# A change to a kernel

A Trainium2 kernel in raw Bass. Each change is traced through the code before it is run; then its result is given, and at the end why.

## The inputs

From the reference program:

~~~python
D_MODEL = 1024
BATCH = 1
SEQ = 1024
DEPTH = 1
D_MIX = 2 * D_MODEL
D_CONV = D_MIX // 2
D_LRU = D_MIX - D_CONV
CONV_GROUPS = 8
LRU_HEADS = 8
LRU_HEAD_DIM = D_LRU // LRU_HEADS
CONV_KERNEL = 31
SHORT_CONV = 4
LRU_C = 8.0
D_IN = 3 * D_CONV + 2 * D_LRU
EPS = 1e-6
GRID_W = 64
CTX_LEN = 256
N_MIXERS = 2
M_HEADS = 4
M_DV = D_MODEL // M_HEADS
M_DK = M_DV // 2
M_CHUNK = 128
M_PROJ = 2 * M_HEADS * M_DK + 2 * M_HEADS * M_DV + 4 * M_HEADS
F_GROUPS = 8
F_GROUP_DIM = D_MODEL // F_GROUPS
FFN_DIM = 2816
CONV_W = 3
_drawn_inputs = setup_inputs
def setup_inputs(seed=0):
    out = dict(first_inputs(seed))
    for name, value in second_inputs(seed + 1).items():
        if name != "x":
            out[name + "_2"] = value
    return out
def setup_inputs(seed=0):
    import zlib
    import numpy as np
    out = dict(_drawn_inputs(seed))
    spreads = {}
    factors = {'dw_b': 3.961,
     'cln_b': 6.651,
     'pw2_b': 3.675,
     'br': 8.0,
     'bi': 5.924,
     'ffn_conv_b_2': 7.823}
    for name, (base, spread) in spreads.items():
        noise = np.random.default_rng([zlib.crc32(name.encode()), seed]).standard_normal(out[name].shape)
        drawn = base * np.exp(spread * noise) if base else spread * noise
        out[name] = __import__('jax').numpy.asarray(drawn.astype(out[name].dtype))
    for name, factor in factors.items():
        out[name] = (out[name] * factor).astype(out[name].dtype)
    return out
~~~

## The kernel

This version passes the check below. Parts that the changes do not touch are left out, as marked.

~~~python
from contextlib import ExitStack
import concourse.bass as bass
from concourse import mybir
F32 = mybir.dt.float32
F32R = mybir.dt.float32r
ALU = mybir.AluOpType
ACT = mybir.ActivationFunctionType
ds = bass.ds
P = 128
EPS = 1e-6
BIG = 1e30
GRID = 64
def block_pair_kernel(nc, A, out):
    x, ctx = A["x"][0], A["ctx_2"][0]
    SEQ, D = x.shape
    CTX = ctx.shape[0]
    KD = D // P
    NT = SEQ // P
    NC = CTX // P
    TAPS = A["dw_w"].shape[1]
# ... lines 21 to 23 left out
    HEADS, DK, DV = 4, P, D // 4
    ALL = CTX + SEQ
    NCH = ALL // P
    HQ = HEADS * DK
    MP = A["m_in_w_2"].shape[2]
    GATE_ROW = MP - 4 * HEADS
    LRU_C = 8.0
    LOG1P_TERMS = 9
    VW = DV + 1
# ... lines 33 to 42 left out
    proj_d = dram("proj_d", [MP, ALL])
    lf_d = dram("lf_d", [2 * HEADS, ALL])
    rows_d = dram("rows_d", [5 * 2 * HEADS, ALL])
    h_d = dram("h_d", [2, SEQ, D])
    act_d = dram("act_d", [FFN, SEQ])
    stage_rows, col, fill = [], {}, [0]
# ... lines 49 to 51 left out
        col[name] = fill[0]
# ... lines 53 to 73 left out
    with ExitStack() as ctxs:
        def sb(name, shape, dt=F32):
            return ctxs.enter_context(nc.sbuf_tensor(name, shape, dt))
# ... lines 77 to 80 left out
        def share(total, *events):
            at_count = 0
            for name, n in events:
                shared[name] = (total, at_count)
                at_count += n
        share("x_high", ("xh_L1", KD), ("xh_G1", KD), ("xh_G2", KD), ("xh_G3", KD), ("xh_c", KD), ("xh_r", NT), ("xh_G6", KD), ("xh_G7", KF))
        share("x_low", ("xl_L1", KD), ("xl_G1", KD), ("xl_G2", KD), ("xl_G3", KD), ("xl_c", KD), ("xl_Gx", KD), ("xl_r", NT), ("xl_G6", KD), ("xl_G7", KF))
# ... lines 88 to 103 stand in the diff
        XL = sb("XL", [P, KD, SEQ], F32R)
        XCH = sb("XCH", [P, KD, CTX], F32R)
        XCL = sb("XCL", [P, KD, CTX], F32R)
        raw = [sb(f"raw{s}", [P, KD, P]) for s in range(2)]
        wh = [sb(f"wh{s}", [P, KD, P], F32R) for s in range(2)]
        wl = [sb(f"wl{s}", [P, KD, P], F32R) for s in range(2)]
        B1 = sb("B1", [P, KD, SEQ])
        B2 = sb("B2", [P, KD, SEQ])
        VP = SEQ + 32
        LP = SEQ + 4
        SCR = sb("SCR", [P, VP + LP + 5 * SEQ])
# ... lines 115 to 117 left out
        ident = sb("ident", [P, P])
        avg = sb("avg", [P, P])
        mask = [sb(f"mask{d}", [P, P]) for d in range(2)]
        CA = sb("CA", [P, KD, 4])
        MOD = sb("MOD", [P, 3 * KD])
        ADA = sb("ADA", [P, 6 * KD, 2])
        SC = sb("SC", [P, 9, KD])
        eps = sb("eps", [P, 1])
        small = sb("small", [P, 6, 16])
        mprev = sb("mprev", [36, NCH])
        PJc = sb("PJc", [P, NJ])
# ... lines 129 to 135 stand in the diff
        T = [SCR[:, 0:SEQ], SCR[:, VP:VP + SEQ]] + [SCR[:, VP + LP + SEQ * n:VP + LP + SEQ * (n + 1)] for n in range(5)]
        LS = T[0][:, 0:5 * 2 * HEADS * ALL // P].rearrange("p (q w) -> p q w", q=5)
        b2 = B2[:].rearrange("p k t -> p (k t)")
        b1 = B1[:].rearrange("p k t -> p (k t)")
        ls_t, sg_t, vc_t, th_t, cs_t = (b2[:, n * D:(n + 1) * D] for n in range(3, 8))
        ada_t = b2[:, 0:3 * D].rearrange("p (k n) -> p k n", k=KD)
# ... lines 142 to 147 stand in the diff
            return PV[:, col[name]:col[name] + n]
        RF, RI, RB, RM, RZ, RO = (b2[0:36, ALL * n:ALL * (n + 1)] for n in range(6))
# ... lines 150 to 164 stand in the diff
        gates_in = ev("gate_weights_landed")
        class Product:
            unit, tile = 0, 0
# ... lines 168 to 175 left out
        GcG, Gc = Product(1), Product(3 * HQ // P)
        GxG, Gx = Product(1), Product(GATE_ROW // P)
        G5 = Product(KD)
# ... lines 179 to 184 left out
        class Chain:
            def __init__(self, eng, name):
                self.eng, self.sem, self.base, self.i, self.n, self.k = eng, ev(name), 0, 0, 0, 0
            def loop(self, i, n):
                self.base, self.i, self.n, self.k = self.base + self.k, i, n, 0
            def done(self, times):
                assert self.k == self.n, (self.k, self.n)
                self.base, self.i, self.n, self.k = self.base + self.n * times, 0, 0, 0
            def sig(self, ins):
                self.k += 1
                ins.then_inc(self.sem, 1)
            def wait(self, back=0):
                self.eng.wait_ge(self.sem, self.i * self.n + (self.base + self.k - back))
            def link(self, ins):
                self.sig(ins)
# ... lines 200 to 205 stand in the diff
            def unit(U, slot, src, kc=KD, counted=False):
                sp.wait_ge(lo_done, U + 1)
                if counted:
                    sp.sem_inc(ev("sp_passed"), 1)
                sp.dma_start(raw[slot][:, 0:kc, :], src).then_inc(landed[slot], 16)
            def token_load(i, s, src):
# ... lines 212 to 214 left out
                sp.dma_start(T[1 + s], src).then_inc(ev(f"tok_in{s}"), 16)
            for name in BEGIN_AT_ONE:
                sp.sem_inc(ev(name), 1)
            sp.wait_ge(*at("stage_zero", 1))
            for t, r, n, src in stage_rows:
                sp.dma_start(SCR[r:r + n, t * P:(t + 1) * P], src).then_inc(ev("stage_in"), 16)
# ... lines 221 to 236 left out
            def l1_unit(j, pos):
                U = 6 * j + pos
                slot = pos % 2
# ... lines 240 to 322 left out
            W = ALL // 16
# ... lines 324 to 330 left out
            sp.dma_start(RI[0:HEADS, :], proj_d[GATE_ROW:GATE_ROW + HEADS, :]).then_inc(ev("rows_in"), 16)
            sp.dma_start(UN[0][32:32 + HEADS, :], proj_d[GATE_ROW + 2 * HEADS:GATE_ROW + 3 * HEADS, :]).then_inc(ev("rows_in"), 16)
# ... lines 333 to 341 left out
            unit(Gx.U + Gx.n - 1, 1, cols_of(m_in_w, 0, KD, (Gx.n - 1) * P))
            unit(G5.U, 0, cols_of(m_out_w, 0, KD, 0))
            proj_store(Gx.n - 2 + Gc.n + 2, 0, (Gx.n - 2) * P, CTX, ALL)
# ... lines 345 to 389 stand in the diff
            unit(G5.U + KD - 1, 1, cols_of(m_out_w, 0, KD, (KD - 1) * P))
            unit(G6.U, 0, cols_of(up_w, 0, KD, FFN))
            for s in range(2):
                sp.wait_ge(*at(f"x2_out{s}", 16 * KD // 2))
            sp.wait_ge(*at("read_free", NT))
# ... lines 395 to 398 left out
            def act_store(j):
                sp.wait_ge(*at("act_sb", j + 1))
                sp.dma_start(act_d[ds(P * j, P), :], T[2]).then_inc(ev("act_out"), 16)
# ... lines 402 to 429 left out
        def _(pool):
            step = Chain(pool, "pool_step")
            tt = nc.gpsimd.tensor_tensor
# ... lines 433 to 504 left out
            with pool.Fori(0, KD // 2) as i:
                for s in range(2):
# ... lines 507 to 509 left out
                    tt(T[4], T[4], T[3], ALU.add).then_inc(ev("ssq_ok"), 1)
                    tt(T[6], T[6], T[5], ALU.add).then_inc(ev("ssq_ok"), 1)
            low_tiles(GcG)
# ... lines 513 to 530 stand in the diff
            nc.gpsimd.memset(T[5], 0.0).then_inc(ev("xssq_zero"), 1)
            with pool.Fori(0, KD // 2) as i:
                for s in range(2):
# ... lines 534 to 536 left out
                    tt(T[4], T[4], T[3], ALU.add).then_inc(ev("yssq_ok"), 1)
            low_tiles(G6)
            for g in range(len(down)):
                last = g == len(down) - 1
# ... lines 541 to 551 left out
        def _(act):
# ... lines 553 to 691 left out
            with act.Fori(0, KD // 2) as i:
                for s in range(2):
# ... lines 694 to 698 left out
                    f(T[3], x1, ACT.Square).then_inc(ev("sq1"), 1)
                    f(T[5], x1, ACT.Square, scale=pcol("final_g", t)).then_inc(ev("sq_ok"), 1)
# ... lines 701 to 703 left out
            for k in range(KD):
                f(XCH[:, k, :], cn[:, k, :], ACT.Identity, scale=SC[:, 4, k:k + 1], bias=ADA[:, k, 1:2]).then_inc(ev("xh_c"), 1)
            act.wait_ge(*at("stat1_ps2", 1))
# ... lines 707 to 723 stand in the diff
                    one(0, 0, g.U + 3, PS[g.T % 2], taken[g.T % 2], (g.U + 1, 0))
            proj_tiles(GcG, 0, CTX, lambda t: pcol("gate_b"))
            proj_tiles(Gc, 1, CTX, lambda t: pcol("m_in_b", t + HEADS))
            proj_tiles(GxG, 1 + Gc.n, SEQ, lambda t: pcol("gate_b"))
# ... lines 728 to 773 stand in the diff
                    t = 2 * i + s
                    b = (G5.T + s) % 2
                    act.wait_ge(unit_used, 2 * i + (G5.U + s + 3))
                    f(B1[:, ds(t, 1), :].rearrange("p a t -> p (a t)"), PS[b][:], ACT.Copy).then_inc(ev("y_sb"), 1)
                    act.wait_ge(*at("yssq_ok", t + 1))
                    f(T[3], PS[b][:], ACT.Square).then_inc(ev("ysq_ok"), 1)
                    act.wait_ge(*at("y_sb", t + 1))
                    act.wait_ge(*at("ysq_ok", t + 1))
                    act.sem_inc(taken[b], 1)
            act.wait_ge(*at("stat2_ps", 1))
            f(T[6], PS[2][:], ACT.Sqrt, bias=eps[:]).then_inc(ev("n2_sd"), 1)
# ... lines 785 to 838 left out
        def _(pe):
            mm = nc.tensor.matmul
# ... lines 841 to 874 left out
            def token(i, s, both=True):
# ... lines 876 to 883 left out
                for k in range(KD):
                    last = nc.tensor.transpose(PS[2 + s][:, k * P:(k + 1) * P], T[3 + s][:, k * P:(k + 1) * P], ident[:])
# ... lines 886 to 894 left out
            for q in range(6):
                pe.wait_ge(*at(f"mod_in{q % 2}", 16 * (q // 2 + 1)))
                w = B2[:, 4 * (q % 2):4 * (q % 2) + 4, :].rearrange("p a (b n) -> p (a b) n", n=4 * P)
                for c in range(4):
                    for k in range(KD):
                        last = mm(PS[3][:, 8 * q + 2 * c:8 * q + 2 * c + 2], w[:, k, c * P:(c + 1) * P], CA[:, k, 0:2],
                                  start=(k == 0), stop=(k == KD - 1))
                last.then_inc(ev("mod_used"), 1)
            def ada(j, half):
                pe.wait_ge(*at("ada_in", 32 * j + 16 * (half + 1)))
                for c in range(3):
                    for k in range(KD):
                        last = mm(PS[3][:, 512 * half + 2 * c:512 * half + 2 * c + 2], ada_t[:, k, c * P:(c + 1) * P], CA[:, k, 2:4],
# ... lines 908 to 910 left out
            with pe.Fori(0, KD) as j:
# ... lines 912 to 918 left out
                for c, ps in enumerate((PS[2], PS[3])):
                    for n, (W, Y) in enumerate(((wh[0], xsH), (wl[0], xsH), (wh[0], xsL))):
                        for h in range(0, SEQ, 512):
                            last = mm(ps[:, h:h + 512], W[:, c, :], Y[:, h:h + 512], start=(n == 0), stop=(n == 2))
# ... lines 923 to 942 left out
            pe.wait_ge(*at("ada_sb", KD))
# ... lines 944 to 951 left out
            pe.wait_ge(*at("xl_c", KD))
            for g in (GcG, Gc):
                tiles(g, X=(XCH, XCL), n=CTX)
# ... lines 955 to 1011 stand in the diff
            stat(PS[2], T[4], "stat2_ps")
            pe.wait_ge(*at("xssq_ok", KD))
            stat(PS[3], T[5], "stat3_ps")
# ... lines 1015 to 1022 left out
            for t in range(NT):
                if t >= 2:
                    pe.wait_ge(*at("fin_sb", t - 1))
                for k in range(KD):
                    last = nc.tensor.transpose(PS[t % 2][:, k * P:(k + 1) * P], B1[:, k, t * P:(t + 1) * P], ident[:])
                last.then_inc(ev("out_ps"), 1)
        @block.vector
        def _(dve):
# ... lines 1031 to 1191 left out
            def g3(t, s, i, ps, tk):
                row = B2[:, ds(t, 1), :].rearrange("p a t -> p (a t)")
# ... lines 1194 to 1251 left out
            for q in range(5):
                reverse(UN[q], RQ[q])
            dve.sem_inc(ev("rows_sb"), 1)
# ... lines 1255 to 1325 stand in the diff
            for k in range(KD):
                dve.wait_ge(*at("y_sb", KD))
                step.link(V.tensor_tensor(B1[:, k, :], B1[:, k, :], T[6], ALU.mult))
                dve.wait_ge(*at(f"x2_in{k % 2}", 16 * (k // 2 + 1)))
                stt(out=B2[:, k, :], in0=B1[:, k, :], scalar=SC[:, 6, k:k + 1], in1=T[k % 2], op0=ALU.mult, op1=ALU.add).then_inc(ev("x3_sb"), 1)
# ... lines 1331 to 1333 left out
            dve.sem_inc(ev("n2_done"), 1)
# ... lines 1335 to 1367 left out
            for g, (k0, kc) in enumerate(down):
# ... lines 1369 to 1372 left out
                def down_evac(t, s, i, ps, tk, g=g):
                    row = B1[:, ds(t, 1), :].rearrange("p a t -> p (a t)")
                    ins = V.tensor_copy(row, ps[:]) if g == 0 else V.tensor_tensor(row, ps[:], row, ALU.add)
# ... lines 1376 to 1404 left out
~~~

## The check

Each version is built for the chip and then run in the instruction-level simulator with its race detector on. The run must end, and the outputs must be finite and agree with the reference within bounds. A version can fail by a data race, a semaphore race, a deadlock, NaN or inf, wrong values, a read of memory that it has not written, or a refusal by the build. The simulator fills memory that was never written with NaN and refuses most reads of bytes that still belong to an earlier tile.

## Change 1, to the kernel above

~~~diff
--- before.py
+++ after.py
@@ -88,16 +88,20 @@
         share("dve_stage", *((n, 1) for n in ("stage_zero", "pv", "pj", "mod_ok", "sc_ok", "var_ok", "n1_ms", "x1_used", "lf_sb", "rows_sb", "rec_zero", "n2_done")))
         share("pe_stage", *((n, 1) for n in ("stage_ps", "mean_ps", "var_ps", "stat1_ps", "stat1_ps2", "stat2_ps", "stat3_ps", "stat4_ps")))
         share("act_stage", *((n, 1) for n in ("lam_e", "ln_sd", "n1_sd1", "n1_sd2", "f_e", "n2_sd", "n3_sd", "n4_sd")))
+        for a, b, n in (("xsh", "w_ok", KD), ("xsl", "va_ok", KD), ("i_ok", "kw_ok", KD), ("r_ok", "t_ps", KD), ("th_ok", "e_ok", KD),
+                        ("m2", "q2_ok", KD), ("mult_ok", "d_ok", KD), ("lx_sb", "s_ps", KD), ("ls_sb", "den_ps", KD), ("a_ok", "num_ps", KD),
+                        ("rms0", "gate_ok", NT // 2 + 1), ("rms1", "hs_ok", NT // 2 + 1)):
+            share(f"{a}_then_{b}", (a, n), (b, 0))
         share("pool_stage", ("msum_zero", 1), ("pads_zero", 2), ("xssq_zero", 1))
         def ev(name):
             name = shared.get(name, (name, 0))[0]
             if name not in sems:
                 sems[name] = sem(name)
             return sems[name]
-        BEGIN_AT_ONE = ("ada_used", "cs_free0", "cs_free1", "res_free0", "res_free1", "read_free", "msum_ok", "num_ps", "xs_ok",
+        BEGIN_AT_ONE = ("ada_used", "cs_free0", "cs_free1", "res_free0", "res_free1", "read_free", "msum_ok", "xs_ok",
                         "ri_ps", "lru_out", "lru_y", "vpad_ok", "cs_out", "proj_out0", "proj_out1", "h_out0", "h_out1",
                         "ffn_conv", "ffn_silu", "act_sb", "xT_sb0", "xT_sb1", "xnT_sb0", "xnT_sb1", "xnT_pe0", "xnT_pe1",
-                        "xT_out0", "xT_out1", "cs_sb", "ada_sb", "p_ok", "num_free", "yT_ok", "act_out", "bx")
+                        "xT_out0", "xT_out1", "cs_sb", "ada_sb", "p_ok", "num_free", "yT_free0", "yT_free1", "act_out", "bx", "h_sb0", "h_sb1")
         def at(name, n):
             return ev(name), n + (1 if name in BEGIN_AT_ONE else shared.get(name, (name, 0))[1])
         XH = sb("XH", [P, KD, SEQ], F32R)
@@ -129,7 +133,7 @@
         PJd = sb("PJd", [P, NJ])
         PJa = sb("PJa", [P, NJ])
         lam4 = sb("lam4", [P, 4, KD])
-        cols = [sb(f"cols{d}", [P, 24]) for d in range(2)]
+        rec_t = [sb(f"rec{d}", [P, HEADS]) for d in range(2)]
         PS = [ctxs.enter_context(nc.psum_tensor(f"PS{b}", [P, SEQ], F32)) for b in range(4)]
         vpad = SCR[:, 0:VP]
         lxpad = SCR[:, VP:VP + LP]
@@ -142,6 +146,7 @@
         xsH = XCH[:].rearrange("p k t -> p (k t)")[:, 0:SEQ]
         xsL = XCL[:].rearrange("p k t -> p (k t)")[:, 0:SEQ]
         xs_t, r_t, i_t, a_t, msum_t = T[2:7]
+        HN = T[4:6]
         def pcol(name, k=0):
             return PV[:, ds(k + col[name], 1)]
         def pvec(name, n):
@@ -150,15 +155,33 @@
         UN = [b1[0:36, 2 * D + ALL * n:2 * D + ALL * (n + 1)] for n in range(4)] + [RB]
         RQ = [RI, RF, RO, RZ, RM]
         M = []
-        for flat in (b1, b2):
-            off, m = 0, {}
-            for name, n, k in (("q", HQ, HEADS), ("k", HQ, HEADS), ("v", D, D // P), ("M", HQ, HEADS), ("U", HQ, HEADS),
-                               ("kw", HQ, HEADS), ("va", HEADS * VW, HEADS), ("q2", HQ, HEADS), ("p", HQ, HEADS),
-                               ("h", D, HEADS), ("C", HEADS * VW, HEADS)):
-                m[name] = flat[:, off:off + n].rearrange("p (k n) -> p k n", k=k)
-                off += n
-            m["rows"] = flat[0:3 * HEADS, off:off + P]
+        for d, flat in enumerate((b1, b2)):
+            m = {}
+            def take(buf, off, *parts):
+                for name, n, k in parts:
+                    m[name] = buf[:, off:off + n].rearrange("p (k n) -> p k n", k=k)
+                    off += n
+                return off
+            loaded = [("q", HQ, HEADS), ("k", HQ, HEADS), ("v", D, D // P), ("U", HQ, HEADS), ("M", HQ, HEADS)]
+            n_loaded = sum(n for _, n, _ in loaded)
+            m["slots"] = []
+            for slot, (buf, off) in enumerate(((flat, 0), (SCR, d * n_loaded))):
+                end = take(buf, off, *loaded)
+                m["slots"].append({name: m[name] for name, _, _ in loaded} | {
+                    "qkv": buf[:, off:off + 2 * HQ + D].rearrange("p (k n) -> p k n", n=P),
+                    "kv": buf[:, off + HQ:off + 2 * HQ + D].rearrange("p (k n) -> p k n", n=P),
+                    "UM": buf[:, off + 2 * HQ + D:end].rearrange("p (k n) -> p k n", n=P)})
+            end = take(flat, n_loaded, ("kw", HQ, HEADS), ("va", HEADS * VW, HEADS), ("q2", HQ, HEADS), ("p", HQ, HEADS),
+                       ("h", D, HEADS), ("C", HEADS * VW, HEADS))
             M.append(m)
+        NCOL = 3 * 2 * HEADS
+        COLS = b1[:, end:end + NCH * NCOL].rearrange("p (c n) -> p c n", n=NCOL)
+        ECOL = b2[:, end:end + NCH * 4 * HEADS].rearrange("p (c n) -> p c n", n=4 * HEADS)
+        ROWS = b2[0:NCOL, n_loaded + HQ:n_loaded + HQ + ALL]
+        def chunk_of(n, d):
+            if isinstance(n, int):
+                return n if d == 0 else (NC - 1 - n if n < NC else NC + NCH - 1 - n)
+            return n if d == 0 else n * -1 + (NC + NCH - 1)
         landed = [sem("landed0"), sem("landed1")]
         hi_done, lo_done, unit_used = sem("hi_done"), sem("lo_done"), sem("unit_used")
         taken = [sem("psum_taken0"), sem("psum_taken1")]
@@ -200,6 +223,28 @@
                 self.wait()
         def bc(a, n):
             return a.rearrange("p (h o) -> p h o", o=1).to_broadcast([a.shape[0], a.shape[1], n])
+        def recurrence(eng, prepare, heads, step=None, steps=0):
+            def pair(k, at4, seq, seq_next, more=True):
+                nxt = at4 + 1
+                if more:
+                    prepare(k + nxt // 4, nxt % 4 // 2, nxt % 2, seq_next)
+                heads(k, at4 // 2, at4 % 2, seq)
+            assert NC == 2 and NT % 2 == 0
+            prepare(0, 0, 0, False)
+            for u in range(4):
+                pair(0, u, False, u == 3)
+            with eng.Fori(0, NT // 2 - 1) as i:
+                if step:
+                    step.loop(i, steps)
+                for u in range(4):
+                    pair(i + 1, u, True, True)
+            if step:
+                step.done(NT // 2 - 1)
+            for u in range(4):
+                pair(NCH // 2 - 1, u, True, True, u < 3)
+        def indices(k, slot, d):
+            n, x = 2 * k + slot, 4 * k + (2 * slot + d)
+            return n, x, n + -NC, x + -2 * NC
         block = ctxs.enter_context(nc.Block())
         @block.sync
         def _(sp):
@@ -345,45 +390,53 @@
             proj_store(Gx.n - 1 + Gc.n + 2, 1, (Gx.n - 1) * P, CTX, ALL)
             sp.wait_ge(*at("rows_sb", 1))
             for q, (f, b) in enumerate(zip(RQ, UN)):
-                sp.dma_start(rows_d[q * 2 * HEADS:q * 2 * HEADS + HEADS, :], f[0:HEADS, :]).then_inc(ev("rows_out"), 16)
-                sp.dma_start(rows_d[q * 2 * HEADS + HEADS:(q + 1) * 2 * HEADS, :], b[32:32 + HEADS, :]).then_inc(ev("rows_out"), 16)
+                for d, r in enumerate((f[0:HEADS, :], b[32:32 + HEADS, :])):
+                    row = (2 * q + d) * HEADS if q < 3 else NCOL + (2 * d + q - 3) * HEADS
+                    sp.dma_start(rows_d[row:row + HEADS, :], r).then_inc(ev("rows_out"), 16)
             sp.wait_ge(*at("rows_out", 16 * 10))
             for s in range(2):
                 sp.wait_ge(*at(f"proj_out{s}", 16 * (1 + (Gc.n + Gx.n) // 2)))
-            def chunk_load(n, d, c, first=False, outputs=True):
-                m = M[d]
-                if not first:
-                    sp.wait_ge(*at(f"chunk_free{d}", n))
-                def load(dst, src, name="chunk_in"):
-                    sp.dma_start(dst, src).then_inc(ev(f"{name}{d}"), 16)
-                for dst, r0, k in ((m["k"], HQ, HEADS), (m["v"], 2 * HQ, D // P)):
-                    load(dst, proj_d[r0:r0 + k * P, :].rearrange("(h p) t -> p h t", p=P)[:, :, ds(c, P)])
-                for q in range(3):
-                    r = q * 2 * HEADS + d * HEADS
-                    load(m["rows"][q * HEADS:(q + 1) * HEADS, :], rows_d[r:r + HEADS, ds(c, P)])
-                for q, dst in ((3, m["U"]), (4, m["M"])):
-                    r = q * 2 * HEADS + d * HEADS
-                    load(dst, rows_d[r:r + HEADS, ds(c, P)].rearrange("(o h) t -> o h t", o=1).to_broadcast([P, HEADS, P]))
-                if outputs:
-                    load(m["q"], proj_d[0:HQ, :].rearrange("(h p) t -> p h t", p=P)[:, :, ds(c, P)], "q_in")
-            for j in range(NC):
-                chunk_load(j, 0, j * P, j == 0, False)
-                chunk_load(j, 1, (NC - 1 - j) * P, j == 0, False)
-            with sp.Fori(0, NT) as j:
-                chunk_load(j + NC, 0, j * P + CTX)
-                chunk_load(j + NC, 1, j * (-P) + (ALL - P))
+            sp.dma_start(ROWS, rows_d[0:NCOL, :]).then_inc(ev("gate_rows_in"), 16)
+            def chunk_load(n, d, slot, outputs=True):
+                m = M[d]["slots"][slot]
+                if not isinstance(n, int) or n >= 2:
+                    sp.wait_ge(*at(f"chunk_free{d}", n + -1))
+                c = chunk_of(n, d) * P
+                r0 = 0 if outputs else HQ
+                sp.dma_start(m["qkv" if outputs else "kv"],
+                             proj_d[r0:2 * HQ + D, :].rearrange("(h p) t -> p h t", p=P)[:, :, ds(c, P)]).then_inc(ev(f"chunk_in{d}{slot}"), 16)
+                r = NCOL + 2 * HEADS * d
+                sp.dma_start(m["UM"], rows_d[r:r + 2 * HEADS, ds(c, P)].rearrange("(o h) t -> o h t", o=1)
+                             .to_broadcast([P, 2 * HEADS, P])).then_inc(ev(f"chunk_in{d}{slot}"), 16)
+            def h_store(j, d):
+                sp.wait_ge(*at(f"h_sb{d}", j + 1))
+                sp.dma_start(h_d[d][ds((chunk_of(j + NC, d) + -NC) * P, P), :], M[d]["h"].rearrange("p h e -> p (h e)")).then_inc(ev(f"h_out{d}"), 16)
+            for n in range(4):
                 for d in range(2):
-                    sp.wait_ge(*at(f"h_sb{d}", j + 1))
-                    t = j * P if d == 0 else j * (-P) + (SEQ - P)
-                    sp.dma_start(h_d[d][ds(t, P), :], M[d]["h"].rearrange("p h e -> p (h e)")).then_inc(ev(f"h_out{d}"), 16)
+                    chunk_load(n, d, n % 2, n >= NC)
+            with sp.Fori(0, NT // 2 - 1) as i:
+                for u in range(2):
+                    for d in range(2):
+                        h_store(2 * i + u, d)
+                        chunk_load(2 * i + (u + NC + 2), d, u)
+            for j in range(NT - 2, NT):
+                for d in range(2):
+                    h_store(j, d)
+            def read_load(c, s, free=None):
+                o = T[s].rearrange("p (k t) -> p k t", k=KD)
+                for d, B in enumerate((B1, B2)):
+                    sp.dma_start(B[:, ds(c, 1), :], h_d[d].rearrange("(c p) e -> p c e", p=P)[:, ds(c, 1), :]).then_inc(ev(f"h_in{s}"), 16)
+                if free is not None:
+                    sp.wait_ge(*at("read_free", free))
+                sp.dma_start(o, proj_d[GATE_ROW - D:GATE_ROW, :].rearrange("(k p) t -> p k t", p=P)[:, :, ds(P * c + CTX, P)]).then_inc(ev(f"o_in{s}"), 16)
             for d in range(2):
                 sp.wait_ge(*at(f"h_out{d}", 16 * NT))
-            with sp.Fori(0, NT) as c:
-                sp.wait_ge(*at("read_free", c))
-                sp.dma_start(T[0], h_d[0][ds(P * c, P), :]).then_inc(ev("read_in"), 16)
-                sp.dma_start(T[1], h_d[1][ds(P * c, P), :]).then_inc(ev("read_in"), 16)
-                sp.dma_start(T[2].rearrange("p (k t) -> p k t", k=KD),
-                             proj_d[GATE_ROW - D:GATE_ROW, :].rearrange("(k p) t -> p k t", p=P)[:, :, ds(P * c + CTX, P)]).then_inc(ev("read_in"), 16)
+                sp.wait_ge(*at(f"chunk_free{d}", NCH))
+            for s in range(2):
+                read_load(s, s)
+            with sp.Fori(0, NT // 2 - 1) as i:
+                for s in range(2):
+                    read_load(2 * i + s + 2, s, 2 * i + s + 1)
             with sp.Fori(0, (KD - 2) // 2) as i:
                 for s in range(2):
                     unit(G5.U + 1 + 2 * i + s, 1 - s, cols_of(m_out_w, 0, KD, 2 * P * i + (1 + s) * P))
@@ -513,18 +566,20 @@
             low_tiles(Gc)
             low_tiles(GxG)
             low_tiles(Gx)
-            def q2(j, d):
-                pool.wait_ge(*at(f"q_in{d}", 16 * (j + 1)))
-                pool.wait_ge(*at("w_ok", 2 * NC + 2 * j + d + 1))
-                pool.wait_ge(*at("num_ps", HEADS * (2 * j + d)))
-                tt(M[d]["q2"], M[d]["q"], M[d]["U"], ALU.mult).then_inc(ev("q2_ok"), 1)
-            with pool.Fori(0, NT) as j:
-                for d in range(2):
-                    q2(j, d)
-            with pool.Fori(0, NT) as c:
-                pool.wait_ge(*at("so_ok", c + 1))
-                o = T[2].rearrange("p (k t) -> p k t", k=KD)
-                tt(o, o, bc(pvec("m_norm_g_2", KD), P), ALU.mult).then_inc(ev("gate_ok"), 1)
+            def q2(j, d, slot):
+                m = M[d]["slots"][slot]
+                pool.wait_ge(*at("w_ok", 2 * j + (2 * NC + d + 1)))
+                pool.wait_ge(*at("dc_ps", HEADS * 2 * j + HEADS * (2 * NC + d - 1)))
+                tt(M[d]["q2"], m["q"], m["U"], ALU.mult).then_inc(ev("q2_ok"), 1)
+            with pool.Fori(0, NT // 2) as i:
+                for u in range(2):
+                    for d in range(2):
+                        q2(2 * i + u, d, u)
+            with pool.Fori(0, NT // 2) as i:
+                for s in range(2):
+                    pool.wait_ge(*at(f"o_in{s}", 16 * i + 16))
+                    o = T[s].rearrange("p (k t) -> p k t", k=KD)
+                    tt(o, o, bc(pvec("m_norm_g_2", KD), P), ALU.mult).then_inc(ev("gate_ok"), 1)
             pool.wait_ge(*at("read_free", NT))
             pool.wait_ge(*at("xl_r", NT))
             nc.gpsimd.memset(T[4], 0.0).then_inc(ev("yssq_ok"), 1)
@@ -707,17 +762,18 @@
             f(T[3], PS[2][:], ACT.Sqrt, bias=eps[:]).then_inc(ev("n1_sd1"), 1)
             act.wait_ge(*at("n1_ms", 1))
             f(T[3], T[1], ACT.Sqrt, bias=eps[:]).then_inc(ev("n1_sd2"), 1)
-            def proj_tiles(g, n0, width, bias):
+            def proj_tiles(g, n0, width, bias, first=0, end=None, fn=ACT.Identity):
                 def one(t, par, u_wait, ps, tk, hi_args):
                     s = (n0 + par) % 2
                     high_at(*hi_args)
                     act.wait_ge(unit_used, u_wait)
                     act.wait_ge(*at(f"proj_out{s}", 8 * t + 8 * (n0 - s)))
-                    f(B1[:, s, 0:width], ps[:, 0:width], ACT.Identity, bias=bias(t)).then_inc(ev("proj_sb"), 1)
+                    f(B1[:, s, 0:width], ps[:, 0:width], fn, bias=bias(t)).then_inc(ev("proj_sb"), 1)
                     act.wait_ge(*at("proj_sb", t + (n0 + 1)))
                     act.sem_inc(tk, 1)
+                end = end or g.n
                 if g.n >= 2:
-                    with act.Fori(0, g.n // 2) as i:
+                    with act.Fori(first // 2, end // 2) as i:
                         for s in range(2):
                             one(2 * i + s, s, 2 * i + (g.U + s + 3), PS[(g.T + s) % 2], taken[(g.T + s) % 2], (g.U + 1 + s, i))
                 else:
@@ -728,46 +784,54 @@
             act.wait_ge(*at("f_in", 32))
             step.link(f(LS[:, 1, :], LS[:, 0, :], ACT.Abs))
             f(LS[:, 1, :], LS[:, 1, :], ACT.Exp, scale=-1.0).then_inc(ev("f_e"), 1)
-            proj_tiles(Gx, 2 + Gc.n, SEQ, lambda t: pcol("m_in_b", t))
-            def chunk(q, n, d, j=None):
-                m = M[d]
-                act.wait_ge(*at(f"chunk_in{d}", 112 * n + 112))
+            proj_tiles(Gx, 2 + Gc.n, SEQ, lambda t: pcol("m_in_b", t), 0, Gx.n - KD)
+            proj_tiles(Gx, 2 + Gc.n, SEQ, lambda t: pcol("m_in_b", t), Gx.n - KD, Gx.n, ACT.Sigmoid)
+            act.wait_ge(*at("cols_sb", 1))
+            f(ECOL, COLS[:, :, 2 * HEADS:NCOL], ACT.Exp).then_inc(ev("ecol"), 1)
+            def weights(k, slot, d, seq):
+                m = M[d]["slots"][slot]
+                n, x, j, y = indices(k, slot, d)
+                act.wait_ge(*at(f"chunk_in{d}{slot}", 32 * k + 32))
                 f(m["U"], m["U"], ACT.Exp).then_inc(ev("w_ok"), 1)
-                act.wait_ge(*at("t_ps", q + 1))
+                if seq:
+                    act.wait_ge(*at("d_ok", y + 1))
+                    f(m["M"], m["M"], ACT.Exp, scale=-1.0).then_inc(ev("e_ok"), 1)
+                act.wait_ge(*at("t_ps", x + 1))
                 act.wait_ge(*at("rec_zero", 1))
-                f(m["va"][:, :, 0:DV], PS[1][:].rearrange("p (h e) -> p h e", h=HEADS), ACT.Copy).then_inc(ev("va_ok"), 1)
-                act.wait_ge(*at("cols_sb", q + 1))
-                f(cols[d][:, 12:20], cols[d][:, 4:12], ACT.Exp).then_inc(ev("eg_ok"), 1)
-                if j is not None:
-                    x = 2 * j + d
-                    act.wait_ge(*at("d_ok", x + 1))
-                    f(m["M"], m["M"], ACT.Exp, scale=-1.0).then_inc(ev("e_ok"), 1)
-                    for h in range(HEADS):
-                        act.wait_ge(*at("rec_ok", HEADS * x + h + 1))
-                        if h == 0:
-                            act.wait_ge(*at(f"h_out{d}", 16 * j))
-                        bank = (PS[2][:, 512:512 + DV], PS[3][:, 0:DV])[h % 2]
-                        f(m["h"][:, h, :], bank, ACT.Copy, scale=cols[d][:, 20 + h:21 + h]).then_inc(ev("num_free"), 1)
-                    act.wait_ge(*at("num_free", HEADS * x + HEADS))
-                    act.sem_inc(ev(f"h_sb{d}"), 1)
-            for n in range(NC):
-                for d in range(2):
-                    chunk(2 * n + d, n, d)
-            with act.Fori(0, NT) as j:
-                for d in range(2):
-                    chunk(2 * j + (2 * NC + d), j + NC, d, j)
-            with act.Fori(0, NT) as c:
-                step.loop(c, 1)
-                act.wait_ge(*at("read_in", 48 * c + 48))
-                f(T[2], T[2], ACT.Sigmoid).then_inc(ev("so_ok"), 1)
+                f(M[d]["va"][:, :, 0:DV], PS[1][:].rearrange("p (h e) -> p h e", h=HEADS), ACT.Copy).then_inc(ev("va_ok"), 1)
+            def heads(k, slot, d, seq):
+                if not seq:
+                    return
+                n, x, j, y = indices(k, slot, d)
+                act.wait_ge(*at("rec_ok", y + 1))
+                act.wait_ge(*at(f"h_out{d}", 16 * j))
+                for h in range(HEADS):
+                    act.wait_ge(*at("num_ps", HEADS * y + (h // 2 * 2 + 2)))
+                    f(M[d]["h"][:, h, :], PS[3][:, DV * h:DV * (h + 1)], ACT.Copy, scale=rec_t[d][:, h:h + 1]).then_inc(ev("num_free"), 1)
+                act.wait_ge(*at("num_free", HEADS * y + HEADS))
+                act.sem_inc(ev(f"h_sb{d}"), 1)
+            recurrence(act, weights, heads)
+            def read_ssq(c):
                 act.wait_ge(*at("hs_ok", c + 1))
                 for h in range(HEADS):
-                    ins = f(T[3][:, h * DV:(h + 1) * DV], T[0][:, h * DV:(h + 1) * DV], ACT.Square, accum_out=small[:, 3, h:h + 1])
+                    e = slice(h * DV, (h + 1) * DV)
+                    ins = f(B2[:, ds(c, 1), e].rearrange("p a e -> p (a e)"), B1[:, ds(c, 1), e].rearrange("p a e -> p (a e)"), ACT.Square,
+                            accum_out=small[:, 3, h:h + 1])
                 step.link(ins)
                 f(small[:, 4, 0:HEADS], small[:, 3, 0:HEADS], ACT.Sqrt, scale=1.0 / DV, bias=eps[:]).then_inc(ev("hrms"), 1)
+            def read_high(c, s):
                 act.wait_ge(*at("yT_ok", c + 1))
-                f(XH[:, :, ds(P * c, P)], T[5].rearrange("p (k t) -> p k t", k=KD), ACT.Copy).then_inc(ev("xh_r"), 1)
-            step.done(NT)
+                f(XH[:, :, ds(P * c, P)], T[2 + s].rearrange("p (k t) -> p k t", k=KD), ACT.Copy).then_inc(ev("xh_r"), 1)
+            read_ssq(0)
+            read_ssq(1)
+            with act.Fori(0, NT // 2 - 1) as i:
+                step.loop(i, 2)
+                for s in range(2):
+                    read_ssq(2 * i + s + 2)
+                    read_high(2 * i + s, s)
+            step.done(NT // 2 - 1)
+            read_high(NT - 2, 0)
+            read_high(NT - 1, 1)
             with act.Fori(0, KD // 2) as i:
                 for s in range(2):
                     high_at(G5.U + 1 + s, i)
@@ -955,57 +1019,71 @@
             pe.wait_ge(*at("xl_Gx", KD))
             tiles(GxG)
             tiles(Gx)
-            NUM = [PS[2][:, 512:512 + VW], PS[3][:, 0:VW]]
-            DC = [PS[3][:, 512:512 + VW], PS[0][:, 512:512 + VW]]
-            def chunk(q, n, d, j=None):
-                m = M[d]
-                pe.wait_ge(*at(f"chunk_in{d}", 112 * n + 112))
-                pe.wait_ge(*at("kw_ok", q))
-                pe.wait_ge(*at("va_ok", q))
-                pe.wait_ge(*at("c_ok", HEADS * q))
+            DC = [PS[2][:, 512:512 + VW], PS[0][:, 512:512 + VW]]
+            DEN = PS[0][:, SEQ - HEADS:SEQ]
+            pe.wait_ge(taken[0], (G5.T + 1) // 2 + 1)
+            pe.wait_ge(taken[1], G5.T // 2 + 1)
+            pe.wait_ge(*at("gate_rows_in", 16))
+            for c in range(NCH):
+                last = nc.tensor.transpose(PS[1][:, NCOL * c:NCOL * (c + 1)], ROWS[:, P * c:P * (c + 1)], ident[0:NCOL, 0:NCOL])
+            last.then_inc(ev("cols_ps"), 1)
+            def transposes(k, slot, d, seq):
+                m = M[d]["slots"][slot]
+                n, x, j, y = indices(k, slot, d)
+                pe.wait_ge(*at(f"chunk_in{d}{slot}", 32 * k + 32))
+                if isinstance(x, int) and x == 0:
+                    pe.wait_ge(*at("cols_sb", 1))
+                pe.wait_ge(*at("kw_ok", x))
                 for h in range(HEADS):
                     nc.tensor.transpose(PS[0][:, h * P:(h + 1) * P], m["k"][:, h, :], ident[:])
+                pe.wait_ge(*at("va_ok", x))
                 for h in range(D // P):
-                    nc.tensor.transpose(PS[1][:, h * P:(h + 1) * P], m["v"][:, h, :], ident[:])
-                nc.tensor.transpose(PS[0][:, 512:512 + 3 * HEADS], m["rows"], ident[0:3 * HEADS, 0:3 * HEADS]).then_inc(ev("t_ps"), 1)
-                if j is not None:
-                    x = 2 * j + d
-                    pe.wait_ge(*at(f"q_in{d}", 16 * j + 16))
-                    pe.wait_ge(*at("p_ok", x))
+                    last = nc.tensor.transpose(PS[1][:, h * P:(h + 1) * P], m["v"][:, h, :], ident[:])
+                last.then_inc(ev("t_ps"), 1)
+                if seq:
+                    if not (isinstance(y, int) and y == 0):
+                        pe.wait_ge(*at("p_ok", y))
                     for h in range(HEADS):
                         last = mm(PS[2][:, h * P:(h + 1) * P], m["k"][:, h, :], m["q"][:, h, :], start=True, stop=True)
                     last.then_inc(ev("s_ps"), 1)
-                    pe.wait_ge(*at("p_ok", x + 1))
-                    pe.wait_ge(*at("q2_ok", x + 1))
-                pe.wait_ge(*at("va_ok", q + 1))
-                pe.wait_ge(*at("kw_ok", q + 1))
+            def heads(k, slot, d, seq):
+                m = M[d]
+                n, x, j, y = indices(k, slot, d)
+                pe.wait_ge(*at("va_ok", x + 1))
+                pe.wait_ge(*at("kw_ok", x + 1))
+                if seq:
+                    pe.wait_ge(*at("p_ok", y + 1))
+                    pe.wait_ge(*at("q2_ok", y + 1))
+                    pe.wait_ge(*at("c_ok", HEADS * x))
+                    for h in range(HEADS):
+                        mm(DEN[:, h:h + 1], m["p"][:, h, :], m["va"][:, h, DV:VW], start=True, stop=False)
+                        last = mm(DEN[:, h:h + 1], m["q2"][:, h, :], m["C"][:, h, DV:VW], start=False, stop=True)
+                    last.then_inc(ev("den_ps"), 1)
+                    pe.wait_ge(*at("num_free", HEADS * y))
                 for h in range(HEADS):
-                    if j is not None:
-                        if h >= 2:
-                            pe.wait_ge(*at("num_free", HEADS * x + h - 1))
-                        else:
-                            pe.wait_ge(*at("num_free", HEADS * x))
-                        mm(NUM[h % 2], m["p"][:, h, :], m["va"][:, h, :], start=True, stop=False)
-                        mm(NUM[h % 2], m["q2"][:, h, :], m["C"][:, h, :], start=False, stop=True).then_inc(ev("num_ps"), 1)
+                    if seq:
+                        num = PS[3][:, DV * h:DV * (h + 1)]
+                        mm(num, m["p"][:, h, :], m["va"][:, h, 0:DV], start=True, stop=False)
+                        mm(num, m["q2"][:, h, :], m["C"][:, h, 0:DV], start=False, stop=True).then_inc(ev("num_ps"), 1)
                     if h >= 2:
-                        pe.wait_ge(*at("c_ok", HEADS * q + h - 1))
+                        pe.wait_ge(*at("c_ok", HEADS * x + (h - 1)))
+                    elif not seq:
+                        pe.wait_ge(*at("c_ok", HEADS * x))
+                    elif h == 1:
+                        pe.wait_ge(*at("rec_ok", y + 1))
                     mm(DC[h % 2], m["kw"][:, h, :], m["va"][:, h, :], start=True, stop=True).then_inc(ev("dc_ps"), 1)
-            pe.wait_ge(taken[0], (G5.T + 1) // 2 + 1)
-            pe.wait_ge(taken[1], G5.T // 2 + 1)
-            pe.wait_ge(*at("rec_zero", 1))
-            for n in range(NC):
-                for d in range(2):
-                    chunk(2 * n + d, n, d)
-            with pe.Fori(0, NT) as j:
-                for d in range(2):
-                    chunk(2 * j + (2 * NC + d), j + NC, d, j)
+            recurrence(pe, transposes, heads)
             pe.wait_ge(*at("c_ok", HEADS * 2 * NCH))
-            with pe.Fori(0, NT) as c:
-                pe.wait_ge(*at("hn_ok", c + 1))
-                pe.wait_ge(*at("yT_ok", c))
-                for k in range(KD):
-                    last = nc.tensor.transpose(PS[0][:, k * P:(k + 1) * P], T[4][:, k * P:(k + 1) * P], ident[:])
-                last.then_inc(ev("hT_ps"), 1)
+            pe.wait_ge(*at("kw_ok", 2 * NCH))
+            with pe.Fori(0, NT // 2) as i:
+                for s in range(2):
+                    c = 2 * i + s
+                    pe.wait_ge(*at("hn_ok", c + 1))
+                    pe.wait_ge(*at(f"yT_free{s}", i))
+                    for k in range(KD):
+                        last = nc.tensor.transpose(PS[s][:, k * P:(k + 1) * P],
+                                                   HN[s][:, k * P:(k + 1) * P], ident[:])
+                    last.then_inc(ev("hT_ps"), 1)
             pe.wait_ge(*at("xl_r", NT))
             tiles(G5)
             pe.wait_ge(*at("yssq_ok", KD + 1))
@@ -1255,71 +1333,87 @@
             dve.wait_ge(*at("rows_out", 16 * 10))
             for s in range(2):
                 dve.wait_ge(*at(f"proj_out{s}", 16 * (1 + (Gc.n + Gx.n) // 2)))
+            dve.wait_ge(*at("cols_ps", 1))
+            V.tensor_copy(COLS, PS[1][:, 0:NCH * NCOL].rearrange("p (c n) -> p c n", n=NCOL)).then_inc(ev("cols_sb"), 1)
             for d in range(2):
                 step.link(V.memset(M[d]["C"], 0.0))
                 step.link(V.memset(M[d]["va"][:, :, DV:VW], 1.0))
             dve.sem_inc(ev("rec_zero"), 1)
-            NUM = [PS[2][:, 512:512 + VW], PS[3][:, 0:VW]]
-            DC = [PS[3][:, 512:512 + VW], PS[0][:, 512:512 + VW]]
-            def chunk(q, n, d, j=None):
-                m = M[d]
-                a, en, eg, rec = cols[d][:, 0:4], cols[d][:, 12:16], cols[d][:, 16:20], cols[d][:, 20:24]
-                dve.wait_ge(*at("t_ps", q + 1))
-                V.tensor_copy(cols[d][:, 0:12], PS[0][:, 512:512 + 3 * HEADS]).then_inc(ev("cols_sb"), 1)
-                if j is not None:
-                    x = 2 * j + d
-                    dve.wait_ge(*at(f"chunk_in{d}", 112 * n + 112))
-                    dve.wait_ge(*at("cols_sb", q + 1))
-                    step.link(V.tensor_tensor(m["M"], m["M"], bc(a, P), ALU.subtract))
+            dve.wait_ge(*at("cols_sb", 1))
+            dve.wait_ge(*at("ecol", 1))
+            step.link(V.tensor_scalar(ECOL[:, :, 0:2 * HEADS], ECOL[:, :, 0:2 * HEADS], float(DK) ** 0.5, None, ALU.mult))
+            DC = [PS[2][:, 512:512 + VW], PS[0][:, 512:512 + VW]]
+            DEN = PS[0][:, SEQ - HEADS:SEQ]
+            def col(cols, q, n, d):
+                return cols[:, ds(chunk_of(n, d), 1), (2 * q + d) * HEADS:(2 * q + d + 1) * HEADS].rearrange("p a h -> p (a h)")
+            def weigh(k, slot, d, seq):
+                m, w = M[d]["slots"][slot], M[d]
+                n, x, j, y = indices(k, slot, d)
+                if seq:
+                    dve.wait_ge(*at(f"chunk_in{d}{slot}", 32 * k + 32))
+                    step.link(V.tensor_tensor(m["M"], m["M"], bc(col(COLS, 0, n, d), P), ALU.subtract))
                     stt(out=m["M"], in0=m["M"], scalar=0.0, in1=mask[d][:].rearrange("p (o t) -> p o t", o=1).to_broadcast([P, HEADS, P]), op0=ALU.max, op1=ALU.add).then_inc(ev("d_ok"), 1)
-                dve.wait_ge(*at("eg_ok", q + 1))
-                V.tensor_tensor(m["kw"], PS[0][:, 0:HQ].rearrange("p (h n) -> p h n", h=HEADS), bc(eg, P), ALU.mult).then_inc(ev("kw_ok"), 1)
-                if j is not None:
-                    step.link(V.tensor_scalar(en, en, float(DK) ** 0.5, None, ALU.mult))
-                    dve.wait_ge(*at("s_ps", x + 1))
-                    dve.wait_ge(*at("e_ok", x + 1))
-                    V.tensor_tensor(m["p"], PS[2][:, 0:HQ].rearrange("p (h n) -> p h n", h=HEADS), m["M"], ALU.mult).then_inc(ev("p_ok"), 1)
+                dve.wait_ge(*at("t_ps", x + 1))
+                V.tensor_tensor(w["kw"], PS[0][:, 0:HQ].rearrange("p (h n) -> p h n", h=HEADS), bc(col(ECOL, 1, n, d), P), ALU.mult).then_inc(ev("kw_ok"), 1)
+                if seq:
+                    dve.wait_ge(*at("s_ps", y + 1))
+                    dve.wait_ge(*at("e_ok", y + 1))
+                    V.tensor_tensor(w["p"], PS[2][:, 0:HQ].rearrange("p (h n) -> p h n", h=HEADS), m["M"], ALU.mult).then_inc(ev("p_ok"), 1)
+            def heads(k, slot, d, seq):
+                n, x, j, y = indices(k, slot, d)
+                if seq:
+                    dve.wait_ge(*at("den_ps", y + 1))
+                    dve.wait_ge(*at(f"h_sb{d}", j))
+                    r = rec_t[d][:]
+                    step.link(stt(out=r, in0=DEN, scalar=-1.0, in1=col(ECOL, 0, n, d), op0=ALU.mult, op1=ALU.max))
+                    step.link(V.tensor_tensor(r, DEN, r, ALU.max))
+                    V.reciprocal(r, r).then_inc(ev("rec_ok"), 1)
                 last = P - 1 if d == 0 else 0
-                dve.wait_ge(*at("w_ok", q + 1))
+                dve.wait_ge(*at("w_ok", x + 1))
                 for h in range(HEADS):
-                    if j is not None:
-                        dve.wait_ge(*at("num_ps", HEADS * x + h + 1))
-                        den, r = NUM[h % 2][:, DV:VW], rec[:, h:h + 1]
-                        step.link(V.tensor_scalar(r, den, -1.0, en[:, h:h + 1], ALU.mult, ALU.max))
-                        step.link(V.tensor_tensor(r, den, r, ALU.max))
-                        V.reciprocal(rec[:, h:h + 1], rec[:, h:h + 1]).then_inc(ev("rec_ok"), 1)
-                    dve.wait_ge(*at("dc_ps", HEADS * q + h + 1))
-                    dve.wait_ge(*at("c_ok", HEADS * q + h))
-                    stt(out=m["C"][:, h, :], in0=m["C"][:, h, :], scalar=m["U"][:, h, last:last + 1], in1=DC[h % 2],
+                    dve.wait_ge(*at("dc_ps", HEADS * x + (h + 1)))
+                    C = M[d]["C"][:, h, :]
+                    stt(out=C, in0=C, scalar=M[d]["slots"][slot]["U"][:, h, last:last + 1], in1=DC[h % 2],
                         op0=ALU.mult, op1=ALU.add).then_inc(ev("c_ok"), 1)
-                dve.wait_ge(*at("c_ok", HEADS * q + HEADS))
+                dve.wait_ge(*at("c_ok", HEADS * x + HEADS))
                 dve.sem_inc(ev(f"chunk_free{d}"), 1)
-            for n in range(NC):
-                for d in range(2):
-                    chunk(2 * n + d, n, d)
-            with dve.Fori(0, NT) as j:
-                step.loop(j, 2 * (2 + 2 * HEADS))
-                for d in range(2):
-                    chunk(2 * j + (2 * NC + d), j + NC, d, j)
-            step.done(NT)
-            with dve.Fori(0, NT) as c:
-                step.loop(c, 2)
-                dve.wait_ge(*at("read_in", 48 * c + 48))
-                V.tensor_tensor(T[0], T[0], T[1], ALU.add).then_inc(ev("hs_ok"), 1)
+            recurrence(dve, weigh, heads, step, 4 * 3)
+            def read_sum(c, s, i):
+                dve.wait_ge(*at(f"h_in{s}", 32 * i + 32))
+                row = B1[:, ds(c, 1), :]
+                V.tensor_tensor(row, row, B2[:, ds(c, 1), :], ALU.add).then_inc(ev("hs_ok"), 1)
+            def read_norm(c, s, i):
                 dve.wait_ge(*at("hrms", c + 1))
                 step.link(V.reciprocal(small[:, 5, 0:HEADS], small[:, 4, 0:HEADS]))
                 dve.wait_ge(*at("hs_ok", c + 1))
-                V.tensor_tensor(T[4].rearrange("p (h e) -> p h e", h=HEADS), T[0].rearrange("p (h e) -> p h e", h=HEADS),
+                if not isinstance(c, int) or c >= 2:
+                    dve.wait_ge(*at("hT_ps", c + -1))
+                V.tensor_tensor(HN[s].rearrange("p (h e) -> p h e", h=HEADS), B1[:, ds(c, 1), :].rearrange("p a (h e) -> p (a h) e", h=HEADS),
                                 bc(small[:, 5, 0:HEADS], DV), ALU.mult).then_inc(ev("hn_ok"), 1)
+            def read_gate(c, s):
                 dve.wait_ge(*at("hT_ps", c + 1))
                 dve.wait_ge(*at("gate_ok", c + 1))
-                V.tensor_tensor(T[5], PS[0][:], T[2], ALU.mult).then_inc(ev("yT_ok"), 1)
+                V.tensor_tensor(T[2 + s], PS[s][:], T[s], ALU.mult).then_inc(ev("yT_ok"), 1)
+                dve.wait_ge(*at("yT_ok", c + 1))
+                dve.sem_inc(ev(f"yT_free{s}"), 1)
+                dve.sem_inc(ev("read_free"), 1)
                 dve.wait_ge(*at("xh_r", c + 1))
-                step.link(V.tensor_tensor(XL[:, :, ds(P * c, P)], T[5].rearrange("p (k t) -> p k t", k=KD),
-                                          XH[:, :, ds(P * c, P)].bitcast(F32), ALU.subtract))
-                dve.sem_inc(ev("xl_r"), 1)
-                dve.sem_inc(ev("read_free"), 1)
-            step.done(NT)
+                V.tensor_tensor(XL[:, :, ds(P * c, P)], T[2 + s].rearrange("p (k t) -> p k t", k=KD),
+                                XH[:, :, ds(P * c, P)].bitcast(F32), ALU.subtract).then_inc(ev("xl_r"), 1)
+                dve.wait_ge(*at("xl_r", c + 1))
+            read_sum(0, 0, 0)
+            read_norm(0, 0, 0)
+            read_sum(1, 1, 0)
+            read_norm(1, 1, 0)
+            with dve.Fori(0, NT // 2 - 1) as i:
+                step.loop(i, 2)
+                for s in range(2):
+                    read_sum(2 * i + s + 2, s, i + 1)
+                    read_gate(2 * i + s, s)
+                    read_norm(2 * i + s + 2, s, i + 1)
+            step.done(NT // 2 - 1)
+            read_gate(NT - 2, 0)
+            read_gate(NT - 1, 1)
             dve.wait_ge(*at("n2_sd", 1))
             step.link(V.reciprocal(T[6], T[6]))
             dve.wait_ge(*at("xssq_zero", 1))
~~~

### Trace

1. Hunks in order.
   - Semaphore sharing: twelve new pairs; `num_ps` and `yT_ok` leave `BEGIN_AT_ONE`; `yT_free0/1` and `h_sb0/1` join.
   - `cols` becomes `rec_t`; `HN = T[4:6]`.
   - `M` is rebuilt with two slots, the second in `SCR`; `COLS`, `ECOL` and `ROWS` are added.
   - `recurrence` and `indices` are added.
   - SP: the `rows_d` layout, `chunk_load`, `h_store` and `read_load` change.
   - Pool: `q2` and the gate multiply change.
   - ACT: sigmoid moves into the projection; `weights`, `heads`, `read_ssq` and `read_high` are new.
   - PE: one batch of row transposes, `DEN` in `PS[0]`, numerators in `PS[3]`, `PS[s]` for the read.
   - DVE: `weigh`, `heads`, `read_sum`, `read_norm`, `read_gate`.

2. Layout. `n_loaded` = 512+512+1024+512+512 = 3072. The rest is 512+1028+512+512+1024+1028 = 4616, so `end` = 7688. `COLS` takes 240 columns (to 7928) and `ECOL` 160, both below 8192. `ROWS` is b2[3584:4864], over `va` and `q2` of d=1. Could those be written early? DVE's memset of `va` follows `dve.wait_ge(*at("cols_ps", 1))`, and ACT's copy waits on `rec_zero`; PE has read `ROWS` by then. `RB` and `RM` also lie there, and the load follows `rows_out` at 160.

3. Row order. For q<3, `row = (2*q+d)*HEADS` gives a at 0-7, en at 8-15 and eg at 16-23. `ECOL` is the exponential of columns 8-23, so its q=0 is en and its q=1 is eg, as `col(ECOL, 0, ...)` and `col(ECOL, 1, ...)` read them. U and M rows are 24+8d and 28+8d, matching the `UM` order. `chunk_of(2, 1)` = 2+10-1-2 = 9 and its store goes to 9-2 = 7, the last block. These agree.

4. Recurrence order. Every engine runs prepare(x+1), then heads(x). At u=3 of the prologue, prepare is (1,0,0): x=4, y=0, with `seq` true. Loop k is 1..3 and the tail is k=4 with `more` false at u=3, giving 20 pairs. DVE links per trip: four in `weigh` and eight in `heads`, 12 = `4 * 3`.

5. Is there a cycle? ACT weights(x+1) needs d_ok and t_ps of x+1. DVE supplies d_ok before it waits for `e_ok`. PE transposes(x+1) need only kw_ok and va_ok of x. PE heads(x) needs p_ok and q2_ok of x, while DVE heads(x) follows weigh(x+1). SP's `h_store(j,0)`, then `chunk_load(n+2,0)`, waits `chunk_free0` at n+1, which DVE reaches after heads(x). No cycle appears.

6. Single buffers `kw`, `va`, `p`, `q2`. Pair x+2 has the same d. DVE reaches weigh(x+2) after heads(x) has waited for all four `dc_ps`. ACT's `va` copy waits for a t_ps that PE issues after heads(x), and matmuls finish in order. Pool's `dc_ps` bound is 4*(2j+4+d-1), all pairs through x-2. Each writer is held.

7. PSUM. `DEN` and `DC[1]` share `PS[0]`'s second bank. Can PE write `DC[1]` while DVE reads `DEN`? `elif h == 1: pe.wait_ge(*at("rec_ok", y + 1))` prevents it; the next `DEN` write waits `c_ok` at 4x. Numerators 0,1 and 2,3 share banks, and ACT waits `h // 2 * 2 + 2`, so both writes to a bank are over. On accumulation, the Trainium skill's PSUM page says a starting matmul clears a bank's written bits; each two-matmul group finishes before the next starts, so no partial sum is lost. DVE's `stt` and `tensor_tensor` each have one PSUM input.

8. Slot reuse. `chunk_load(n)` for n>=2 waits `chunk_free` at n-1, so chunk n-2 is finished. The two DMAs of one `chunk_in{d}{slot}` are followed by another load only after that, so the threshold 32k+32 has one meaning. What else last used `SCR` before slot 1 is partly left out.

9. Does the read phase deadlock? `read_load(s, s)` passes c and s, leaving `free` None, so the first two loads do not wait. `read_load(2, 0, 1)` issues both h DMAs before its `read_free` wait, so DVE's `read_sum(2, 0, 1)` can get 64 before `read_gate(0, 0)`. No deadlock.

10. That same early issue raises a question about `h_in0`. SP's order is: load 0 (two DMAs on `h_in0`, one on `o_in0`), load 1 (two on `h_in1`, one on `o_in1`), then at i=0 load 2, with two more DMAs on `h_in0`. No wait stands between load 0's h DMAs and load 2's. DVE's first wait is `dve.wait_ge(*at(f"h_in{s}", 32 * i + 32))` = 32. Four DMAs, worth 64, may be in flight together.

11. Does queue order close it? The Trainium skill's DMA page says completion on an issuing engine is not first-in first-out: a DMA spreads over up to 16 engines that finish independently, and two in-flight DMAs sharing a semaphore can fill one another's count. So 32 can be met partly by load 2 while part of rows B1[:,0] or B2[:,0] is still landing. `read_sum(0)` then reads those rows, with no other wait covering them.

12. Later loads. Load 3's `h_in1` DMAs follow load 2's `read_free` at 1, which DVE gives after `read_sum(1)`; load 4 follows `read_free` at 2, after `read_sum(2)`. Only loads 0 and 2 meet. `o_in0` is safe, because its second DMA stands behind `read_free`.

13. Remaining read places. `HN[s]` is rewritten after `hT_ps` at c-1. `PS[s]` is rewritten after `yT_free{s}` at i. `T[2+s]` is rewritten after `xh_r` and `xl_r`. `small` is ordered by `hs_ok` following the linked reciprocal. Links are two per trip on ACT and on DVE. `gate_ok` and `hs_ok` sit on a base of 5, which rests on unprinted `rms` increments.

14. Weighing. Arithmetic, layout, PSUM and slot order hold in the printed lines. The open place is the first wait on `h_in0`, which increments of load 0 and load 2 can both meet. A detector that holds same-queue DMAs unordered should report a semaphore race there; one that takes them in order would let it pass. The forecast is a semaphore race, with a pass as the main alternative.

Verdict before the run: it fails with a semaphore race (chance of passing: 35 in 100).

### Result

The version failed with a semaphore race.

~~~text
SemaphoreRace: DVE (I-6984) waits for semaphore $186 h_in0 >= 32, which can be met by SP (I-738) (incremented it to 16), SP (I-739) (incremented it to 32) and also by SP (I-763) (incremented it to 48), SP (I-770) (incremented it to 64): on hardware the wait may pass after either.
~~~

## Trying a fix

Steps 10 and 11 found this fault. On `h_in0`, SP I-738 and I-739 are load 0's counts to 16 and 32; I-763 and I-770 are load 2's to 48 and 64. SP must see each slot's first 32 before reusing its semaphore.

~~~diff
--- before.py
+++ after.py
@@ -437,4 +437,5 @@
             with sp.Fori(0, NT // 2 - 1) as i:
                 for s in range(2):
+                    sp.wait_ge(*at(f"h_in{s}", 32 * i + 32))
                     read_load(2 * i + s + 2, s, 2 * i + s + 1)
             with sp.Fori(0, (KD - 2) // 2) as i:
~~~

Load 2's increments now follow both of load 0's, so `h_in0 >= 32` has one meaning; `h_in1` gets the same guard. The new wait needs only DMAs already issued, so it adds no cycle. It stands ahead of the h loads, while `read_free` stays behind them, so `read_sum(2, 0, 1)` is still fed before `read_gate(0, 0)`. The main risk is a later race or wrong value that this stop hid, likely around left-out users of `SCR`. Chance of passing: 82 in 100.

The patched version passed the check.

The run confirms that the wait on `h_in{s}` closes the reported race and that no second failure lay behind it in the check; the patched version was not run on a chip. The patch cures the fault and keeps the two-slot reads. It gives up the overlap of load 2's h DMAs with load 0's. The waits on `h_in1`, and those of later trips, are met already and add no order.

## Why change 1 failed

The deciding rule is on the Trainium skill's DMA page: DMAs from one issuing engine do not complete in order, and two in flight on one semaphore can fill each other's count.

The kernel before change 1 waited for `read_free` at c before all three loads, so only one trip was in flight. A run on the chip could give wrong values: the page reports stale partitions measured on trn2, here rows of `B1` or `B2` summed before landing. Change 1 was not run on a chip.

The trace in hindsight. Steps 10 and 11 decided it, and the message bears them out. Step 12's limit to loads 0 and 2 holds on recount. Step 4's "Every engine" is too wide: in the printed code ACT, PE and DVE call `recurrence`, while Pool runs `q2` in a loop of its own and SP has its own load order; the count of pairs and links stands. Step 5's "need only kw_ok and va_ok of x" is too narrow: the printed `transposes` also waits for `chunk_in{d}{slot}` and, where `seq` holds and `y` is not 0, for `p_ok` of the pair before; neither wait makes a cycle, so that step's conclusion stands. The result settles step 14's doubt whether the checker takes the increments of these same-queue DMAs on `h_in0` in order: it does not. Step 8 rested partly on left-out lines about earlier users of `SCR`, and step 13 on unprinted `rms` increments; the patched version's pass shows no simulator failure from either. No second fault was named.

To carry over. When a later load uses a semaphore again, check that its DMAs are ordered after the wait for the earlier load, or after the increments that this wait counts; a wait that the issuing engine meets only after those DMAs does not protect it.
